# A change to a kernel

A Trainium2 kernel in Tile for eight cores. Each change is traced through the code before it is run; then its result is given, and at the end why.

## The inputs

From the reference program:

~~~python
D_MODEL = 1024
BATCH = 1
SEQ = 512
DEPTH = 4
N_MIXERS = 4
EPS = 1e-6
D_FF = 2816
FFN_CONV = 3
D_RNN = 1280
LRU_BLOCKS = 10
LRU_BLK = D_RNN // LRU_BLOCKS
LRU_CONV = 4
LRU_C = 8.0
D_INNER = 2 * D_MODEL
SSD_HEAD_DIM = 64
SSD_HEADS = D_INNER // SSD_HEAD_DIM
SSD_GROUPS = 4
SSD_HPG = SSD_HEADS // SSD_GROUPS
SSD_STATE = 128
SSD_CONV = 4
SSD_CHUNK = 128
SSD_GN = SSD_GROUPS * SSD_STATE
SSD_CONV_DIM = D_INNER + 2 * SSD_GN
SSD_IN = D_INNER + SSD_CONV_DIM + SSD_HEADS
SWA_HEAD_DIM = 64
SWA_Q_HEADS = D_MODEL // SWA_HEAD_DIM
SWA_KV_HEADS = 4
SWA_GQA = SWA_Q_HEADS // SWA_KV_HEADS
SWA_IN = (SWA_Q_HEADS + 2 * SWA_KV_HEADS) * SWA_HEAD_DIM
WINDOW = 128
SWA_BLOCK = 128
ROPE_THETA = 500000.0
ROT_DIM = SWA_HEAD_DIM // 4
HGRN_EXPAND = 128
HGRN_HEADS = D_MODEL // HGRN_EXPAND
HGRN_DK = HGRN_EXPAND
HGRN_DV = D_MODEL // HGRN_HEADS
HGRN_FD = HGRN_HEADS * HGRN_DK
HGRN_IN = 2 * HGRN_FD + 2 * D_MODEL
HGRN_CHUNK = 64
N_LRU = (DEPTH + 3) // 4
~~~

The reference program's inputs, by name, type and shape, before any split over the cores:

~~~text
x: bfloat16 [1, 512, 1024]
mix_norm: bfloat16 [4, 1024]
ffn_norm: bfloat16 [4, 1024]
ffn_w_up: bfloat16 [4, 1024, 5632]
ffn_conv_w: bfloat16 [4, 3, 5632]
ffn_conv_b: bfloat16 [4, 5632]
ffn_w_down: bfloat16 [4, 2816, 1024]
lru_w_in: bfloat16 [1, 1024, 2560]
lru_conv_w: bfloat16 [1, 4, 1280]
lru_conv_b: bfloat16 [1, 1280]
lru_w_gate: bfloat16 [1, 10, 128, 256]
lru_b_gate: bfloat16 [1, 10, 256]
lru_lambda: bfloat16 [1, 1280]
lru_w_out: bfloat16 [1, 1280, 1024]
ssd_w_in: bfloat16 [1, 1024, 5152]
ssd_conv_w: bfloat16 [1, 4, 3072]
ssd_conv_b: bfloat16 [1, 3072]
ssd_dt_bias: bfloat16 [1, 32]
ssd_a_log: bfloat16 [1, 32]
ssd_d: bfloat16 [1, 32]
ssd_norm: bfloat16 [1, 2048]
ssd_w_out: bfloat16 [1, 2048, 1024]
swa_w_in: bfloat16 [1, 1024, 1536]
swa_q_norm: bfloat16 [1, 64]
swa_k_norm: bfloat16 [1, 64]
swa_sinks: bfloat16 [1, 16]
swa_w_out: bfloat16 [1, 1024, 1024]
hgrn_w_in: bfloat16 [1, 1024, 4096]
hgrn_norm: bfloat16 [1, 128]
hgrn_w_out: bfloat16 [1, 1024, 1024]
hgrn_lower_bounds: bfloat16 [4, 1024]
~~~

## The kernel

This version passes the check below. Parts that the changes do not touch are left out, as marked.

~~~python
import math
import ml_dtypes
import numpy as np
import concourse.bass as bass
from concourse import mybir
ALL = ("core_a", "core_b", "hbm")
F32 = mybir.dt.float32
BF = mybir.dt.bfloat16
H16 = mybir.dt.float16
ACT = mybir.ActivationFunctionType
ALU = mybir.AluOpType
AX = mybir.AxisListType
EPS = 1e-6
HALO = 4
MANUAL = {mybir.EngineType.PE}
A2A, AG = 3.2, 2.9
LAG = 2
def input_shard_spec():
    return {
        "ffn_w_down": (None, ALL, None),
        "ssd_w_out": (None, ALL, None),
        "swa_w_out": (None, ALL, None),
        "hgrn_w_out": (None, ALL, None),
    }
def _tables():
# ... lines 26 to 46 left out
    fl["scanone"] = np.tile((np.arange(256) % 64 != 0).astype(np.float64)[None, :], (128, 1))
# ... lines 48 to 61 left out
def kernel(tc, ins, outs):
    nc = tc.nc
    tables = [(nc.inline_tensor(a, name=f"tab{i}_np"), a.shape[1], off) for i, (a, off) in enumerate(_tables())]
    NS = 2
    import contextlib
    es = contextlib.ExitStack()
    with es:
        def pool(name, bufs, **kw):
            return es.enter_context(tc.tile_pool(name=name, bufs=bufs, **kw))
        const = pool("const", 1)
        wpool = pool("w", 1)
        work = pool("work", 2)
        small = pool("small", 3)
        psA = pool("psA", 4, space=bass.MemoryType.PSUM)
        psB = pool("psB", 2, space=bass.MemoryType.PSUM)
        psC = pool("psC", 2, space=bass.MemoryType.PSUM)
        pid = nc.sync.partition_id()
# ... lines 79 to 83 left out
        warm = const.tile([128, 1], F32, name="warm")
        nc.vector.memset(warm[:], 1.0)
        nc.scalar.activation(warm[:], warm[:], ACT.Ln)
        tabs = [const.tile([128, n], F32 if i in (0, 3) else BF, name=f"tab{i}") for i, (_, n, _) in enumerate(tables)]
        for i in (1, 0):
            nc.scalar.dma_start(out=tabs[i][:], in_=tables[i][0][:, :])
        xres = [const.tile([128, 256], F32, name=f"xres{h}") for h in range(NS)]
        xin = const.tile([32, NS, 1024], BF, name="xin")
# ... lines 92 to 94 left out
        PN = const.tile([64, 128], BF, name="PN")
        nc.scalar.dma_start(out=PN[0:32, :], in_=ins["mix_norm"].rearrange("l (b p) -> (l b) p", p=128))
        nc.scalar.dma_start(out=PN[32:64, :], in_=ins["ffn_norm"].rearrange("l (b p) -> (l b) p", p=128))
        PL = const.tile([16, 128], BF, name="PL")
# ... lines 99 to 107 left out
        def wtile(name, shape, tag=None, bufs=1):
            return wpool.tile(shape, BF, name=name, tag=tag or name, bufs=bufs)
        def kview(ap):
            return ap.rearrange("(b p) c -> p b c", p=128)
# ... lines 112 to 124 left out
        PF = const.tile([16, 704], BF, name="PF")
# ... lines 126 to 131 left out
        PS = const.tile([27, 128], BF, name="PS")
# ... lines 133 to 146 left out
        brow = const.tile([128, 160], BF, name="brow")
# ... lines 148 to 151 left out
        nc.sync.dma_start(out=brow[:, 12:14], in_=ins["swa_sinks"][0, bass.ds(pid * 2, 2)].partition_broadcast(128))
        nc.sync.dma_start(out=brow[:, 16:80], in_=ins["swa_q_norm"][0, :].partition_broadcast(128))
        nc.sync.dma_start(out=brow[:, 80:144], in_=ins["swa_k_norm"][0, :].partition_broadcast(128))
        selrow = const.tile([128, 8], F32, name="selrow")
        selt = nc.inline_tensor(
            np.ascontiguousarray(
                (np.arange(8)[:, None] // 2 == np.arange(8)[None, :] // 2).astype(np.float32) / 512.0
            ),
            name="seltab",
        )
        nc.sync.dma_start(out=selrow[:], in_=selt[bass.ds(pid, 1), :].rearrange("o c -> (o c)").partition_broadcast(128))
        for i in (2, 3):
            nc.sync.dma_start(out=tabs[i][:], in_=tables[i][0][:, :])
        w_up, w_dn = [None] * 4, [None] * 4
        W = {}
# ... lines 167 to 169 left out
            def a():
                w_up[l] = wtile(f"w_up{l}", [128, 8, 704], "w_up", 2)
                w_dn[l] = wtile(f"w_dn{l}", [128, 3, 1024], "w_dn", 2)
                return [
                    (w_up[l][:, :, 0:352], wu[:, :, bass.ds(pid * 352, 352)]),
                    (w_dn[l][0:96, 2, :], wd[256:352, :]),
                ]
            def b():
                return [
                    (w_up[l][:, :, 352:704], wu[:, :, bass.ds(pid * 352 + 2816, 352)]),
                    (w_dn[l][:, 0:2, :], wd[0:256, :].rearrange("(b p) c -> p b c", p=128)),
                ]
# ... lines 182 to 185 left out
        def ssd_a():
            W["ssdc"] = t = wtile("w_ssdc", [128, 8, 512], "w_in", 2)
            return [
                (t[:, :, 0:256], sw[:, :, bass.ds(pid * 256 + 2048, 256)]),
                (t[:, :, 256:384], sw[:, :, bass.ds(g2 * 128 + 4096, 128)]),
                (t[:, :, 384:512], sw[:, :, bass.ds(g2 * 128 + 4608, 128)]),
            ]
        def ssd_b():
            W["ssdz"] = t = wtile("w_ssdz", [128, 8, 260], "w_z")
            W["ssdo"] = o = wtile("w_ssdo", [128, 2, 1024], "w_o", 2)
            return [
                (t[:, :, 0:256], sw[:, :, bass.ds(pid * 256, 256)]),
                (t[:, :, 256:260], sw[:, :, bass.ds(pid * 4 + 5120, 4)]),
                (o[:], ins["ssd_w_out"][0].rearrange("(b p) c -> p b c", p=128)),
            ]
        def swa_a():
            W["swa"] = t = wtile("w_swa", [128, 8, 256], "w_z")
            return [
                (t[:, :, 0:128], aw[:, :, bass.ds(pid * 128, 128)]),
                (t[:, :, 128:192], aw[:, :, bass.ds(g2 * 64 + 1024, 64)]),
            ]
        def swa_b():
            W["swao"] = o = wtile("w_swao", [128, 1, 1024], "w_o", 2)
            return [
                (W["swa"][:, :, 192:256], aw[:, :, bass.ds(g2 * 64 + 1280, 64)]),
                (o[:, 0, :], ins["swa_w_out"][0]),
            ]
        def hgrn_p(j):
            return (W["hg"][:, :, 128 * j : 128 * j + 128], hw[:, :, bass.ds(pid * 128 + 1024 * j, 128)])
        def hgrn_a():
            W["hg"] = wtile("w_hg", [128, 8, 512], "w_in", 2)
            return [hgrn_p(2), hgrn_p(3)]
        def hgrn_b():
            W["hgo"] = o = wtile("w_hgo", [128, 1, 1024], "w_o", 2)
            return [hgrn_p(1), hgrn_p(0), (o[:, 0, :], ins["hgrn_w_out"][0])]
        groups = [None, ffn_groups(0), (ssd_a, ssd_b), ffn_groups(1), (swa_a, swa_b), ffn_groups(2), (hgrn_a, hgrn_b), ffn_groups(3)]
        parts = {}
        def order(later, earlier, cls):
            tc.add_manual_dep(
                later.ins, earlier.ins.name, mybir.DependencyInfo(cls, mybir.DependencyReason.DATA), reason="pace"
            )
        def load(s, part, after, sl=None):
            if s > 7:
                return
            if (s, part) not in parts:
                parts[s, part] = groups[s][part]()
            todo = parts[s, part]
            todo = todo if sl is None else todo[0:1] if sl == 0 else todo[1:]
            for dst, src in todo:
                d = nc.sync.dma_start(out=dst, in_=src)
                if after is not None:
                    order(d, after, mybir.DependencyClass.Sync)
        def tb(nm):
            for t, (_, _, off) in zip(tabs, tables):
                if nm in off:
                    return t[:, off[nm][0] : off[nm][0] + off[nm][1]]
        identb, sel = tb("ident"), tb("sel")
        ident = const.tile([128, 128], H16, name="ident")
        nc.vector.tensor_copy(out=ident[:], in_=identb)
        mhalf = const.tile([128, 4], F32, name="mhalf")
        nc.vector.memset(mhalf[:], -0.5)
        ones256 = const.tile([128, 256], BF, name="ones256")
        nc.gpsimd.memset(ones256[:], 1.0)
        for h in range(NS):
            ps = psC.tile([128, 256], F32, name="psx", tag="c")
# ... lines 251 to 256 left out
        def rows_to_cols(P, n, name):
            t = const.tile([128, n], F32, name=name)
            tp = psC.tile([128, n], BF, name="tp", tag="c")
            nc.tensor.transpose(tp[:], P[:], identb[0:n, 0:n])
            nc.vector.tensor_copy(out=t[:], in_=tp[:])
            return t
        prmN = rows_to_cols(PN, 64, "prmN")
        def diags(name, cols, eng):
            t = work.tile([128, len(cols), 128], BF, name=name, tag="dg", bufs=2)
            for i, c in enumerate(cols):
                if eng is nc.vector:
                    nc.vector.tensor_scalar(t[:, i, :], identb, c, None, ALU.mult)
                else:
                    nc.gpsimd.tensor_tensor(out=t[:, i, :], in0=identb, in1=c.to_broadcast([128, 128]), op=ALU.mult)
            return t
        prmF = const.tile([128, 6, 16], F32, name="prmF")
        hc = const.tile([128, 8], F32, name="hc")
        Aneg = const.tile([128, 4], F32, name="Aneg")
        bro = const.tile([128, 160], F32, name="bro")
        qkw = const.tile([128, 3, 64], F32, name="qkw")
        C = {}
        def setup_ffn():
            nc.vector.memset(prmF[:], 0.0)
            tp = psC.tile([128, 6, 16], BF, name="tpF", tag="c")
            for b in range(2):
                for m in range(3):
                    n = 128 if m < 2 else 96
                    c = 352 * b + 128 * m
                    nc.tensor.transpose(tp[:n, 3 * b + m, :], PF[:, c : c + n], identb[0:16, 0:16])
            for b in range(2):
                nc.vector.tensor_copy(out=prmF[:, 3 * b : 3 * b + 2, :], in_=tp[:, 3 * b : 3 * b + 2, :])
                nc.vector.tensor_copy(out=prmF[0:96, 3 * b + 2, :], in_=tp[0:96, 3 * b + 2, :])
        def setup_late():
# ... lines 290 to 297 left out
            hb = const.tile([128, 8], F32, name="hb")
# ... lines 299 to 310 left out
        HT = [const.tile([128, 8, 512], H16, name=f"HT{i}") for i in range(2)]
        AB = [const.tile([128, 2, HALO + 512], H16, name=f"AB{i}") for i in range(6)]
        for t in AB:
            nc.gpsimd.memset(t[:, :, 0:HALO], 0.0)
        NR = 2
        rcv = [const.tile([128, 8, 256], H16, name=f"rcv{i}") for i in range(NR)]
        ssq_all = [const.tile([128, 8, 2], F32, name=f"ssqall{h}") for h in range(2)]
        fin = [HT[0][:, :, 256 * h : 256 * h + 256].bitcast(BF) for h in range(2)]
        shared = [t[:] for t in HT + rcv + ssq_all]
        cc = es.enter_context(
            tc.collective(replica_groups=[list(range(8))], shared_outs=shared, sems=2 * 8 * NS + 4 * NS)
        )
        nsem = [0]
        def sem():
            nsem[0] += 1
            return cc.sems[nsem[0] - 1]
        def norm_send(gcol, h, dst, gate=None, first=False):
            junk = work.tile([128, 256], BF, name="junk")
            ss = small.tile([128, 1], F32, name="ss")
            if first:
                sqx = work.tile([128, 256], F32, name="sqx", tag="acc1")
# ... lines 332 to 336 left out
            st = psC.tile([128, 1], F32, name="st", tag="c")
            nc.tensor.matmul(st[:], lhsT=tb("gsum"), rhs=ss[:], start=True, stop=True)
            ms = small.tile([128, 1], F32, name="ms")
            nc.vector.tensor_scalar(ms[:], st[:], EPS, None, ALU.add)
            rs = small.tile([128, 1], F32, name="rs")
            nc.gpsimd.tensor_tensor(out=rs[:], in0=ms[:], in1=mhalf[:, 0:1], op=ALU.pow)
            hb_ = work.tile([128, 256], H16, name="hbn")
            nc.vector.tensor_scalar(hb_[:], xres[h][:], rs[:], None, ALU.mult)
            yield 0.1, 1.5
            tp = psC.tile([128, 2, 128], H16, name="tpn", tag="c")
            for c in range(2):
                nc.tensor.transpose(tp[:, c, :], hb_[:, 128 * c : 128 * c + 128], ident[:])
            hs = work.tile([128, 8, 32], H16, name="hs")
# ... lines 350 to 358 left out
            inc = cc.remote_dma_broadcast_einops(o, hs[:], remote_sem=s, repeat="R p b f -> S p b (R f)")
            cc.wait_inc(s, inc, acquire=[o])
            if gate is not None:
                gate(last)
        def rr(gens):
            gens = list(gens)
            while gens:
                pe, lat = 0.0, 0.0
                for g in list(gens):
                    try:
                        p_, l_ = next(g)
                        pe, lat = pe + p_, max(lat, l_)
                    except StopIteration:
                        gens.remove(g)
                yield pe, lat
        def out_proj(kt, h):
            part = work.tile([128, 4, 2, 256], H16, name="part")
            for t in range(2):
                for n in range(2):
                    ps = psB.tile([128, 512], F32, name="pso", tag="b")
                    for i, (l, r) in enumerate(kt):
                        nc.tensor.matmul(
                            ps[:], lhsT=l[:, t::2], rhs=r[:, 512 * n : 512 * n + 512],
                            start=i == 0, stop=i == len(kt) - 1,
                        )
                    o = part[:, 2 * n : 2 * n + 2, t, :]
                    i_ = ps[:].rearrange("p (a b) -> p a b", a=2)
                    if n == 0:
                        nc.scalar.copy(out=o, in_=i_)
                    else:
                        nc.vector.tensor_copy(out=o, in_=i_)
                yield 0.3 * len(kt), 0.1
            r = rcv[h]
            s = sem()
            inc = cc.remote_dma_broadcast_einops(
                r[:], part[:].rearrange("p q t f -> p (q t f)"), remote_sem=s,
                rearrange="R (S a) (j f) -> S (j a) R f", sizes=dict(j=8),
            )
            cc.wait_inc(s, inc, acquire=[r[:]])
            return r
        def reduce_in(r, h):
            ps = psC.tile([128, 256], F32, name="psr", tag="c")
            for i in range(8):
                nc.tensor.matmul(ps[:], lhsT=ident[:], rhs=r[:, i, :], start=i == 0, stop=i == 7)
            return nc.vector.tensor_tensor(out=xres[h][:], in0=ps[:], in1=xres[h][:], op=ALU.add)
        def proj(ps, w, c0, m, src, h):
            for b in range(8):
                nc.tensor.matmul(
                    ps, lhsT=w[:, b, c0 : c0 + m], rhs=src[:, b, 256 * h : 256 * h + 256], start=b == 0, stop=b == 7
                )
        def proj_tok(ps, w, c0, n, src, tok):
            for b in range(8):
                nc.tensor.matmul(
                    ps, lhsT=src[:, b, tok : tok + 128], rhs=w[:, b, c0 : c0 + n], start=b == 0, stop=b == 7
                )
        def conv(ps, dg, nt, ab, h, bias=None, m=128):
            o = HALO + 256 * h - (nt - 1)
            for j in range(nt):
                nc.tensor.matmul(
                    ps, lhsT=dg[:m, j, :m], rhs=ab[:m, o + j : o + j + 256], start=j == 0, stop=j == nt - 1 and bias is None
                )
            if bias is not None:
                nc.tensor.matmul(ps, lhsT=bias, rhs=ones256[:], start=False, stop=True)
        def abh(i, h, m=128):
            return AB[i][:m, :, HALO + 256 * h : HALO + 256 * h + 256]
        def ffn_diags(l):
            return diags("dgF", [prmF[:, 3 * b + m, 3 * l + j : 3 * l + j + 1] for m in range(3) for b in range(2) for j in range(3)], nc.gpsimd)
        def ffn(l, h, src, dg):
            y = work.tile([128, 3, 256], H16, name="ffy")
            def up(m):
                n = 128 if m < 2 else 96
                ps = psA.tile([128, 2, 256], F32, name="psu", tag="a")
                for b in range(2):
                    proj(ps[:n, b, :], w_up[l], 352 * b + 128 * m, n, src, h)
                if m == 1:
                    nc.vector.tensor_copy(out=abh(3 + m, h, n), in_=ps[:n])
                else:
                    nc.scalar.copy(out=abh(3 + m, h, n), in_=ps[:n])
            def act(m):
                n = 128 if m < 2 else 96
                pv = psA.tile([128, 2, 256], F32, name="psv", tag="a")
                for b in (1, 0):
                    conv(pv[:n, b, :], dg[:, 6 * m + 3 * b : 6 * m + 3 * b + 3, :], 3, AB[3 + m][:, b, :], h, m=n)
                t = work.tile([128, 256], H16, name="th")
                nc.scalar.activation(t[:n], pv[:n, 1, :], ACT.Silu, bias=prmF[:n, 3 + m, 12 + l : 13 + l])
                nc.vector.scalar_tensor_tensor(
                    out=y[:n, m, :], in0=pv[:n, 0, :], scalar=prmF[:n, m, 12 + l : 13 + l], in1=t[:n],
                    op0=ALU.add, op1=ALU.mult,
                )
            up(0)
            yield 2.0, 0.0
            up(1)
            yield 2.0, 0.0
            act(0)
            yield 0.8, 0.0
            up(2)
            yield 2.0, 0.0
            act(1)
            yield 0.8, 0.0
            act(2)
            yield 0.8, 1.2
            return [(y[: (128 if m < 2 else 96), m, :], w_dn[l][: (128 if m < 2 else 96), m, :]) for m in range(3)]
        lru_state = const.tile([128, 2], F32, name="lst")
        def lru(h, src, dg):
            y = work.tile([128, 2, 256], H16, name="lruy")
            px = psA.tile([128, 2, 256], F32, name="psu", tag="a")
# ... lines 465 to 468 left out
            pgt = psA.tile([128, 2, 256], F32, name="psu", tag="a")
# ... lines 470 to 472 left out
            pv = psA.tile([128, 2, 256], F32, name="psv", tag="a")
            for s in range(2):
                conv(pv[:, s, :], dg[:, 7 * s : 7 * s + 4, :], 4, AB[0][:, s, :], h, bias=dg[:, 7 * s + 4, :])
            xc = work.tile([128, 2, 256], H16, name="xc", tag="h1")
# ... lines 477 to 479 left out
            for s in range(2):
                pg = psA.tile([128, 2, 256], F32, name="psv", tag="a")
# ... lines 482 to 486 left out
                t = work.tile([128, 2, 256], F32, name=f"tr{s}", tag="tr")
                nc.scalar.activation(t[:], pg[:], ACT.Tanh, scale=0.5)
                tr.append(t)
            a = work.tile([128, 2, 256], F32, name="la_", tag="w1")
            m = work.tile([128, 2, 256], F32, name="lm_", tag="w2")
# ... lines 492 to 495 left out
            sq = work.tile([128, 2, 256], F32, name="sq", tag="w3")
# ... lines 497 to 500 left out
            xg = work.tile([128, 2, 256], H16, name="xg", tag="h2")
# ... lines 502 to 505 left out
            ms = work.tile([128, 2, 256], H16, name="lms", tag="h3")
            nc.scalar.activation(ms[:], m[:], ACT.Sqrt, scale=-1.0, bias=1.0)
            w = work.tile([128, 2, 256], H16, name="lw_", tag="h4")
# ... lines 509 to 513 left out
            hs = work.tile([128, 2, 256], H16, name="lhs", tag="h5")
# ... lines 515 to 524 left out
        Sst = const.tile([128, 256], F32, name="Sst")
        nc.gpsimd.memset(Sst[:], 0.0)
        def ssd_diags():
            p = C["prmS"]
            return diags(
                "dgS", [p[:, c : c + 1] for i in range(4) for c in (4 * i, 4 * i + 1, 4 * i + 2, 4 * i + 3, 16 + i)], nc.gpsimd
            )
        def ssd(h, src, dg):
            w_ssdc, w_ssdz, w_ssdo = W["ssdc"], W["ssdz"], W["ssdo"]
            U, negU, Lst, ones, ssdmask = C["U"], C["negU"], C["Lst"], C["ones"], C["ssdmask"]
            xs = work.tile([128, 4, 256], H16, name="ssdx", tag="A")
            def up(q):
                ps = psA.tile([128, 2, 256], F32, name="psu", tag="a")
                for i in range(2):
                    proj(ps[:, i, :], w_ssdc, 256 * q + 128 * i, 128, src, h)
                if q == 0:
                    nc.vector.tensor_copy(out=abh(q, h), in_=ps[:])
                else:
                    nc.scalar.copy(out=abh(q, h), in_=ps[:])
            def cv(q):
                pv = psA.tile([128, 2, 256], F32, name="psv", tag="a")
                for i in range(2):
                    u = 5 * (2 * q + i)
                    conv(pv[:, i, :], dg[:, u : u + 4, :], 4, AB[q][:, i, :], h, bias=dg[:, u + 4, :])
                nc.scalar.activation(xs[:, 2 * q : 2 * q + 2, :], pv[:], ACT.Silu)
# ... lines 550 to 556 left out
            ssq = work.tile([128, 2], F32, name="ssq")
            gy = work.tile([128, 2, 256], F32, name="gy", tag="B")
            def hb4(ap):
                return ap.unsqueeze(2).to_broadcast([128, 4, 64])
            def gates(c):
                pz = psA.tile([128, 512], F32, name="psu", tag="a")
                proj_tok(pz[:, 0:260], w_ssdz, 0, 260, src, 256 * h + 128 * c)
                zt = work.tile([128, 256], F32, name="zt", tag="acc1")
                nc.scalar.activation(zt[:], pz[:, 0:256], ACT.Silu)
                dr = small.tile([128, 4], F32, name="dr")
                nc.vector.tensor_tensor(out=dr[:], in0=pz[:, 256:260], in1=bro[:, 0:4], op=ALU.add)
                return zt, dr
            def chunk(c, zt, dr):
                ch = slice(128 * c, 128 * c + 128)
                ab = small.tile([128, 4], F32, name="ab")
                nc.vector.scalar_tensor_tensor(out=ab[:], in0=dr[:], scalar=-1.0, in1=dr[:], op0=ALU.mult, op1=ALU.max)
                nc.scalar.activation(ab[:], ab[:], ACT.Exp, scale=-1.0)
                nc.scalar.activation(ab[:], ab[:], ACT.Ln, bias=1.0)
                dt = small.tile([128, 4], F32, name="dt")
                nc.vector.scalar_tensor_tensor(out=dt[:], in0=dr[:], scalar=0.0, in1=ab[:], op0=ALU.max, op1=ALU.add)
                dtA = small.tile([128, 4], H16, name="dtA")
                nc.vector.tensor_tensor(out=dtA[:], in0=dt[:], in1=Aneg[:], op=ALU.mult)
                dtAb = work.tile([128, 4, 128], H16, name="dtAb", tag="w1")
                nc.vector.tensor_copy(out=dtAb[:], in_=dtA[:].unsqueeze(2).to_broadcast([128, 4, 128]))
                tp = psC.tile([128, 3, 128], H16, name="tps", tag="c")
                for i in range(3):
                    nc.tensor.transpose(tp[:, i, :], xs[:, i, ch], ident[:])
                Xt = work.tile([128, 3, 128], H16, name="Xt", tag="h1")
                nc.vector.tensor_copy(out=Xt[:], in_=tp[:])
                yield 0.3, 2.0
                sg = psA.tile([128, 4, 128], F32, name="psu", tag="a")
# ... lines 588 to 593 left out
                cb = psC.tile([128, 128], F32, name="cb", tag="c")
                nc.tensor.matmul(cb[:], lhsT=xs[:, 2, ch], rhs=xs[:, 3, ch], start=True, stop=True)
                pc3 = psB.tile([128, 3, 4], F32, name="pc3", tag="b")
                nc.tensor.matmul(pc3[:, 0, :], lhsT=U, rhs=dtA[:], start=True, stop=True)
                nc.tensor.matmul(pc3[:, 1, :], lhsT=Lst, rhs=dtA[:], start=True, stop=True)
                nc.tensor.matmul(pc3[:, 2, :], lhsT=ones, rhs=dtA[:], start=True, stop=True)
                LT = work.tile([128, 4, 128], F32, name="LT", tag="tr")
                nc.scalar.activation(LT[:], sg[:], ACT.Exp)
                e3 = small.tile([128, 3, 4], F32, name="e3")
                nc.scalar.activation(e3[:], pc3[:], ACT.Exp)
                Xh = Xt[:, 0:2, :].rearrange("p a (b c) -> p (a b) c", c=64)
                xdt = work.tile([128, 4, 64], H16, name="xdt", tag="h2")
                nc.vector.tensor_tensor(out=xdt[:], in0=Xh, in1=hb4(dt[:]), op=ALU.mult)
                xd = work.tile([128, 4, 64], H16, name="xd", tag="h3")
                nc.gpsimd.tensor_tensor(out=xd[:], in0=Xh, in1=hb4(bro[:, 8:12]), op=ALU.mult)
                G = work.tile([128, 4, 128], H16, name="G", tag="w2")
# ... lines 610 to 612 left out
                xw = work.tile([128, 4, 64], H16, name="xw", tag="h4")
                nc.vector.tensor_tensor(out=xw[:], in0=xdt[:], in1=hb4(e3[:, 1, :]), op=ALU.mult)
                yield 0.8, 1.8
                sn = psB.tile([128, 4, 64], F32, name="sn", tag="b")
                nc.tensor.matmul(sn[:], lhsT=Xt[:, 2, :], rhs=xw[:], start=True, stop=True)
                Sb = work.tile([128, 256], H16, name="Sb", tag="Sb")
                nc.vector.tensor_copy(out=Sb[:], in_=Sst[:])
                yy = psA.tile([128, 2, 4, 64], F32, name="yy", tag="a")
# ... lines 621 to 627 left out
                yv = work.tile([128, 4, 64], F32, name="yv", tag="w3")
                nc.vector.tensor_tensor(out=yv[:], in0=yy[:, 0], in1=hb4(e3[:, 0, :]), op=ALU.mult)
                nc.vector.tensor_tensor(out=yv[:], in0=yy[:, 1], in1=yv[:], op=ALU.add)
                nc.vector.tensor_tensor(
                    out=gy[:, c, :], in0=yv[:].rearrange("p a b -> p (a b)"), in1=zt[:], op=ALU.mult
                )
                junk = work.tile([128, 256], BF, name="junk")
                nc.scalar.activation(junk[:], gy[:, c, :], ACT.Square, accum_out=ssq[:, c : c + 1])
            zd = []
            for c in range(2):
                zd.append(gates(c))
                yield 1.1, 0.0
            yield from rr([chunk(c, *zd[c]) for c in range(2)])
            s = sem()
            o = ssq_all[h]
            inc = cc.remote_dma_broadcast_einops(o[:], ssq[:], remote_sem=s, repeat="R p c -> S p R c")
            cc.wait_inc(s, inc, acquire=[o[:]])
            yield 0.0, 5.0
            pr = small.tile([128, 2, 8], F32, name="pr")
            nc.vector.tensor_tensor(
                out=pr[:], in0=o[:].rearrange("p r c -> p c r"),
                in1=selrow[:].unsqueeze(1).to_broadcast([128, 2, 8]), op=ALU.mult,
            )
            rs = small.tile([128, 2], F32, name="rs2")
            nc.vector.tensor_reduce(out=rs[:], in_=pr[:], axis=AX.X, op=ALU.add)
            nc.vector.tensor_scalar(rs[:], rs[:], EPS, None, ALU.add)
            nc.gpsimd.tensor_tensor(out=rs[:], in0=rs[:], in1=mhalf[:, 0:2], op=ALU.pow)
            y = work.tile([128, 2, 256], H16, name="ssdy", tag="C")
            yield 0.0, 2.0
            for c in range(2):
                yn = work.tile([128, 256], H16, name="yn", tag="h5")
                nc.vector.tensor_scalar(yn[:], gy[:, c, :], rs[:, c : c + 1], None, ALU.mult)
                tp = psC.tile([128, 2, 128], H16, name="tps", tag="c")
                for i in range(2):
                    nc.tensor.transpose(tp[:, i, :], yn[:, 128 * i : 128 * i + 128], ident[:])
                for i in range(2):
                    nc.scalar.activation(
                        y[:, i, 128 * c : 128 * c + 128], tp[:, i, :], ACT.Copy, scale=C["prmS"][:, 20 + i : 21 + i]
                    )
            yield 0.6, 0.8
            return [(y[:, i, :], w_ssdo[:, i, :]) for i in range(2)]
        KT = const.tile([64, 128 * 5], H16, name="KT")
        VV = const.tile([128, 5, 64], H16, name="VV")
# ... lines 671 to 673 left out
        def swa(h, src, dg):
            w_swa, w_swao, swamask, swamask0 = W["swa"], W["swao"], C["swamask"], C["swamask0"]
            y = work.tile([128, 256], H16, name="sway", tag="yb")
            def chunk(c):
                b = 2 * h + c
                pq = psA.tile([128, 512], F32, name="psu", tag="a")
# ... lines 680 to 682 left out
                sq = work.tile([128, 3, 64], F32, name="sq3", tag="acc0")
                nc.scalar.activation(sq[:], qk, ACT.Square)
                ms = small.tile([128, 3], F32, name="ms3")
# ... lines 686 to 688 left out
                qn = work.tile([128, 3, 64], F32, name="qn", tag="acc1")
                nc.vector.tensor_tensor(out=qn[:], in0=qk, in1=ms[:].unsqueeze(2).to_broadcast([128, 3, 64]), op=ALU.mult)
                nc.vector.tensor_tensor(out=qn[:], in0=qn[:], in1=qkw[:], op=ALU.mult)
                qr = work.tile([128, 3, 64], H16, name="qr")
# ... lines 693 to 695 left out
                r1 = small.tile([128, 3, 16], F32, name="r1")
                r2 = small.tile([128, 3, 16], F32, name="r2")
# ... lines 698 to 705 left out
                tp = psC.tile([64, 3, 128], H16, name="tps3", tag="c")
                for i in range(3):
                    nc.tensor.transpose(tp[:, i, :], qr[:, i, :], ident[:])
                qT = work.tile([64, 2, 128], H16, name="qT")
                nc.scalar.copy(out=qT[:], in_=tp[:, 0:2, :])
                nc.vector.tensor_copy(out=KT[:, 128 * (b + 1) : 128 * (b + 2)], in_=tp[:, 2, :])
                sc = psA.tile([128, 2, 256], F32, name="psu", tag="a")
# ... lines 713 to 721 left out
                mx = small.tile([128, 2], F32, name="mx")
                nc.vector.tensor_reduce(out=mx[:], in_=sc[:], axis=AX.X, op=ALU.max)
                nc.vector.tensor_tensor(out=mx[:], in0=mx[:], in1=sink, op=ALU.max)
                esk = small.tile([128, 2], F32, name="esk", tag="mx2")
                nc.vector.tensor_tensor(out=esk[:], in0=sink, in1=mx[:], op=ALU.subtract)
                nc.vector.tensor_scalar(mx[:], mx[:], -1.0, None, ALU.mult)
                pe = work.tile([128, 2, 256], F32, name="pe", tag="tr")
                den = small.tile([128, 2], F32, name="den")
# ... lines 730 to 736 left out
                pb = work.tile([128, 2, 256], H16, name="pb", tag="w1")
# ... lines 738 to 740 left out
                tq = psC.tile([128, 4, 128], H16, name="tpq", tag="c")
# ... lines 742 to 744 left out
                pT = work.tile([128, 4, 128], H16, name="pT", tag="w2")
                nc.vector.tensor_copy(out=pT[:], in_=tq[:])
                yield 0.3, 0.6
                po = psC.tile([128, 128], F32, name="po", tag="c")
# ... lines 749 to 758 left out
        km = const.tile([128, 4, 4, 64], BF, name="hkm")
        nc.gpsimd.memset(km[:], 0.0)
        Hst = const.tile([128, 128], F32, name="Hst")
        nc.gpsimd.memset(Hst[:], 0.0)
        CAP = 1e17
        def hgrn(h, src, dg):
            w_hg, w_hgo = W["hg"], W["hgo"]
            qk = work.tile([128, 2, 256], F32, name="hqk", tag="A")
            q, kk = qk[:, 0, :], qk[:, 1, :]
            mix = work.tile([128, 4, 256], H16, name="hmix", tag="B")
            v, sg = (mix[:, i, :].rearrange("p (c d) -> p c d", c=2) for i in range(2))
            qe, ke = mix[:, 2, :], mix[:, 3, :]
            for c in range(2):
                pv = psA.tile([128, 512], F32, name="psu", tag="a")
# ... lines 773 to 776 left out
            pq = psA.tile([128, 2, 256], F32, name="psu", tag="a")
            proj(pq[:, 1, :], w_hg, 128, 128, src, h)
            proj(pq[:, 0, :], w_hg, 0, 128, src, h)
            t = work.tile([128, 256], F32, name="hth", tag="th")
            nc.scalar.activation(t[:], pq[:, 1, :], ACT.Tanh, scale=0.5)
            nc.scalar.activation(q, pq[:, 0, :], ACT.Copy, scale=128.0 ** -0.5)
            f = work.tile([128, 256], F32, name="hf", tag="acc0")
# ... lines 784 to 787 left out
            cum = work.tile([128, 256], F32, name="hcum", tag="acc1")
# ... lines 789 to 793 left out
            e1 = work.tile([128, 256], F32, name="he1", tag="w2")
            nc.scalar.activation(e1[:], cum[:], ACT.Exp)
            nc.vector.tensor_tensor(out=qe, in0=e1[:], in1=q, op=ALU.mult)
            et = small.tile([128, 4], F32, name="het")
            nc.vector.tensor_copy(out=et[:], in_=e1[:].rearrange("p (c s) -> p c s", s=64)[:, :, 63])
            d2 = work.tile([128, 4, 64], F32, name="hd2", tag="w1")
# ... lines 800 to 805 left out
            d3 = work.tile([128, 16, 16], F32, name="hd3", tag="w3")
# ... lines 807 to 811 left out
            qm = work.tile([128, 256], BF, name="hqm", tag="hqm")
# ... lines 813 to 817 left out
            for i in range(4):
                n = 16 * (i + 1)
                d = work.tile([128, 4, 64], F32, name="hd4", tag="w3")
# ... lines 821 to 829 left out
            at = psC.tile([128, 2, 64], F32, name="hat", tag="c")
# ... lines 831 to 837 left out
            am = work.tile([128, 2, 64], H16, name="ham", tag="h4")
# ... lines 839 to 841 left out
            tk = psC.tile([128, 2, 128], H16, name="tps", tag="c")
            for c in range(2):
                nc.tensor.transpose(tk[:, c, :], ke[:, 128 * c : 128 * c + 128], ident[:])
            kt = work.tile([128, 2, 128], H16, name="hkt", tag="h2")
            nc.vector.tensor_copy(out=kt[:], in_=tk[:])
            yield 1.2, 0.8
            po = psA.tile([128, 2, 128], F32, name="hpo", tag="a")
            for c in range(4):
                r = slice(64 * (c % 2), 64 * (c % 2) + 64)
                Sb = work.tile([128, 128], H16, name="hSb", tag="Sb")
                nc.vector.tensor_copy(out=Sb[:], in_=Hst[:])
                nc.tensor.matmul(po[r, c // 2, :], lhsT=qe[:, 64 * c : 64 * c + 64], rhs=Sb[:], start=True, stop=False)
                nc.tensor.matmul(po[r, c // 2, :], lhsT=am[r, c // 2, :], rhs=v[r, c // 2, :], start=False, stop=True)
                ds = psC.tile([128, 128], F32, name="hds", tag="c")
                nc.tensor.matmul(ds[:], lhsT=kt[r, c // 2, :], rhs=v[r, c // 2, :], start=True, stop=True)
                nc.vector.scalar_tensor_tensor(
                    out=Hst[:], in0=Hst[:], scalar=et[:, c : c + 1], in1=ds[:], op0=ALU.mult, op1=ALU.add
                )
                yield 0.3, 0.5
            ss = small.tile([128, 2], F32, name="hss")
            o = work.tile([128, 2, 128], F32, name="ho", tag="C")
            nc.scalar.copy(out=o[:], in_=po[:])
            junk = work.tile([128, 256], BF, name="junk")
# ... lines 865 to 868 left out
            y = work.tile([128, 256], H16, name="hy", tag="yb")
            yn = work.tile([128, 2, 128], H16, name="hyn", tag="h3")
            yield 0.0, 1.8
            tp = psC.tile([128, 2, 128], H16, name="tps", tag="c")
# ... lines 873 to 887 left out
        lk = const.tile([128, 2], F32, name="lk")
        la = const.tile([128, 2], F32, name="la")
        lb_ = const.tile([128, 2], F32, name="lb_")
# ... lines 891 to 904 left out
        def setup(n):
            if n == 0:
                setup_ffn()
                dgs[1] = ffn_diags(0)
            elif n == 1:
                setup_late()
                dgs[2] = ssd_diags()
            elif n in (2, 4, 6):
                dgs[n + 1] = ffn_diags(n // 2)
        def compute(n, h):
            l, sub = n // 2, n % 2
            kt = yield from (mixers[l](h, HT[sub], dgs.get(n)) if sub == 0 else ffn(l, h, HT[sub], dgs[n]))
            if h == 0:
                setup(n)
            r = yield from out_proj(kt, h)
            yield 0.0, A2A
            return r
        def finish(n, h, r):
            l, sub = n // 2, n % 2
            C["add"] = a = reduce_in(r, h)
            tgt = (n + 1, 1) if h == 0 else (n + 2, 0)
            load(*tgt, a, 0)
            if n == 7:
                ob = work.tile([128, 256], BF, name="ob", tag="junk")
                nc.vector.tensor_copy(out=ob[:], in_=xres[h][:])
                s = sem()
                inc = cc.remote_dma_broadcast_einops(fin[h], ob[:], remote_sem=s, repeat="R p f -> S p R f")
                cc.wait_inc(s, inc, acquire=[fin[h]])
                return
            yield from norm_send(
                32 + 8 * l if sub == 0 else 8 * (l + 1), h, HT[1 - sub], gate=lambda i: load(*tgt, i, 1)
            )
            yield 0.25, AG
        def stream(h):
            for n in range(8):
                r = yield from compute(n, h)
                yield from finish(n, h, r)
# ... lines 942 to 967 left out
~~~

## The check

Each version is built for the chip and then run in the instruction-level simulator with its race detector on. The run must end, and the outputs must be finite and agree with the reference within bounds. A version can fail by a data race, a semaphore race, a deadlock, NaN or inf, wrong values, a read of memory that it has not written, or a refusal by the build. The simulator fills memory that was never written with NaN and refuses most reads of bytes that still belong to an earlier tile. Tile gives a tile its slot at its first write; tiles of one tag take their slots in the order in which the code first writes them, while other ready work may be reordered; a deadlock over slots is found when the kernel is built.

## Change 1, to the kernel above

~~~diff
--- before.py
+++ after.py
@@ -152,14 +152,6 @@
         nc.sync.dma_start(out=brow[:, 12:14], in_=ins["swa_sinks"][0, bass.ds(pid * 2, 2)].partition_broadcast(128))
         nc.sync.dma_start(out=brow[:, 16:80], in_=ins["swa_q_norm"][0, :].partition_broadcast(128))
         nc.sync.dma_start(out=brow[:, 80:144], in_=ins["swa_k_norm"][0, :].partition_broadcast(128))
-        selrow = const.tile([128, 8], F32, name="selrow")
-        selt = nc.inline_tensor(
-            np.ascontiguousarray(
-                (np.arange(8)[:, None] // 2 == np.arange(8)[None, :] // 2).astype(np.float32) / 512.0
-            ),
-            name="seltab",
-        )
-        nc.sync.dma_start(out=selrow[:], in_=selt[bass.ds(pid, 1), :].rearrange("o c -> (o c)").partition_broadcast(128))
         for i in (2, 3):
             nc.sync.dma_start(out=tabs[i][:], in_=tables[i][0][:, :])
         w_up, w_dn = [None] * 4, [None] * 4
@@ -313,10 +305,9 @@
         for t in AB:
             nc.gpsimd.memset(t[:, :, 0:HALO], 0.0)
         NR = 2
-        rcv = [const.tile([128, 8, 256], H16, name=f"rcv{i}") for i in range(NR)]
-        ssq_all = [const.tile([128, 8, 2], F32, name=f"ssqall{h}") for h in range(2)]
+        rcv = [const.tile([128, 8, 258], H16, name=f"rcv{i}") for i in range(NR)]
         fin = [HT[0][:, :, 256 * h : 256 * h + 256].bitcast(BF) for h in range(2)]
-        shared = [t[:] for t in HT + rcv + ssq_all]
+        shared = [t[:] for t in HT + rcv]
         cc = es.enter_context(
             tc.collective(replica_groups=[list(range(8))], shared_outs=shared, sems=2 * 8 * NS + 4 * NS)
         )
@@ -371,8 +362,14 @@
                     except StopIteration:
                         gens.remove(g)
                 yield pe, lat
-        def out_proj(kt, h):
-            part = work.tile([128, 4, 2, 256], H16, name="part")
+        def out_proj(kt, h, ssq=None):
+            nf = 256 if ssq is None else 258
+            part = work.tile([128, 4, 2, nf], H16, name="part")
+            if ssq is not None:
+                nc.gpsimd.tensor_copy(
+                    out=part[:, :, :, 256:258].bitcast(F32).rearrange("p q t o -> p q (t o)"),
+                    in_=ssq[:].unsqueeze(1).to_broadcast([128, 4, 2]),
+                )
             for t in range(2):
                 for n in range(2):
                     ps = psB.tile([128, 512], F32, name="pso", tag="b")
@@ -381,25 +378,37 @@
                             ps[:], lhsT=l[:, t::2], rhs=r[:, 512 * n : 512 * n + 512],
                             start=i == 0, stop=i == len(kt) - 1,
                         )
-                    o = part[:, 2 * n : 2 * n + 2, t, :]
+                    o = part[:, 2 * n : 2 * n + 2, t, 0:256]
                     i_ = ps[:].rearrange("p (a b) -> p a b", a=2)
                     if n == 0:
                         nc.scalar.copy(out=o, in_=i_)
                     else:
                         nc.vector.tensor_copy(out=o, in_=i_)
-                yield 0.3 * len(kt), 0.1
-            r = rcv[h]
+                    yield 0.3 * len(kt), 0.1
+            r = rcv[h][:, :, 0:nf]
             s = sem()
             inc = cc.remote_dma_broadcast_einops(
-                r[:], part[:].rearrange("p q t f -> p (q t f)"), remote_sem=s,
+                r, part[:].rearrange("p q t f -> p (q t f)"), remote_sem=s,
                 rearrange="R (S a) (j f) -> S (j a) R f", sizes=dict(j=8),
             )
-            cc.wait_inc(s, inc, acquire=[r[:]])
+            cc.wait_inc(s, inc, acquire=[r])
             return r
         def reduce_in(r, h):
             ps = psC.tile([128, 256], F32, name="psr", tag="c")
+            grouped = r.shape[2] == 258
+            if grouped:
+                q = r[:, :, 256:258].bitcast(F32).rearrange("p (g c) o -> p g (c o)", c=2)
+                rs = small.tile([128, 4], F32, name="rs4")
+                nc.vector.tensor_tensor(out=rs[:], in0=q[:, :, 0], in1=q[:, :, 1], op=ALU.add)
+                nc.vector.tensor_scalar(rs[:], rs[:], 1.0 / 512, EPS * 2.0**-12, ALU.mult, ALU.add)
+                nc.gpsimd.tensor_tensor(out=rs[:], in0=rs[:], in1=mhalf[:], op=ALU.pow)
+                dg = work.tile([128, 4, 128], H16, name="dgR", tag="w4")
+                for g in range(4):
+                    nc.vector.tensor_scalar(dg[:, g, :], ident[:], rs[:, g : g + 1], None, ALU.mult)
             for i in range(8):
-                nc.tensor.matmul(ps[:], lhsT=ident[:], rhs=r[:, i, :], start=i == 0, stop=i == 7)
+                nc.tensor.matmul(
+                    ps[:], lhsT=dg[:, i // 2, :] if grouped else ident[:], rhs=r[:, i, 0:256], start=i == 0, stop=i == 7
+                )
             return nc.vector.tensor_tensor(out=xres[h][:], in0=ps[:], in1=xres[h][:], op=ALU.add)
         def proj(ps, w, c0, m, src, h):
             for b in range(8):
@@ -554,30 +563,32 @@
             cv(0)
             cv(1)
             yield 2.6, 0.0
-            ssq = work.tile([128, 2], F32, name="ssq")
-            gy = work.tile([128, 2, 256], F32, name="gy", tag="B")
+            gy = work.tile([128, 2, 256], H16, name="gy", tag="B")
             def hb4(ap):
                 return ap.unsqueeze(2).to_broadcast([128, 4, 64])
+            dr = small.tile([128, 2, 4], F32, name="dr")
+            zs = []
             def gates(c):
                 pz = psA.tile([128, 512], F32, name="psu", tag="a")
                 proj_tok(pz[:, 0:260], w_ssdz, 0, 260, src, 256 * h + 128 * c)
                 zt = work.tile([128, 256], F32, name="zt", tag="acc1")
                 nc.scalar.activation(zt[:], pz[:, 0:256], ACT.Silu)
-                dr = small.tile([128, 4], F32, name="dr")
-                nc.vector.tensor_tensor(out=dr[:], in0=pz[:, 256:260], in1=bro[:, 0:4], op=ALU.add)
-                return zt, dr
-            def chunk(c, zt, dr):
-                ch = slice(128 * c, 128 * c + 128)
-                ab = small.tile([128, 4], F32, name="ab")
+                nc.vector.tensor_tensor(out=dr[:, c, :], in0=pz[:, 256:260], in1=bro[:, 0:4], op=ALU.add)
+                zs.append(zt)
+            def steps():
+                ab = small.tile([128, 2, 4], F32, name="ab")
                 nc.vector.scalar_tensor_tensor(out=ab[:], in0=dr[:], scalar=-1.0, in1=dr[:], op0=ALU.mult, op1=ALU.max)
                 nc.scalar.activation(ab[:], ab[:], ACT.Exp, scale=-1.0)
                 nc.scalar.activation(ab[:], ab[:], ACT.Ln, bias=1.0)
-                dt = small.tile([128, 4], F32, name="dt")
+                dt = small.tile([128, 2, 4], F32, name="dt")
                 nc.vector.scalar_tensor_tensor(out=dt[:], in0=dr[:], scalar=0.0, in1=ab[:], op0=ALU.max, op1=ALU.add)
-                dtA = small.tile([128, 4], H16, name="dtA")
-                nc.vector.tensor_tensor(out=dtA[:], in0=dt[:], in1=Aneg[:], op=ALU.mult)
+                dtA = small.tile([128, 2, 4], H16, name="dtA")
+                nc.vector.tensor_tensor(out=dtA[:], in0=dt[:], in1=Aneg[:].unsqueeze(1).to_broadcast([128, 2, 4]), op=ALU.mult)
+                return dt, dtA
+            def chunk(c, zt, dt, dtA):
+                ch = slice(128 * c, 128 * c + 128)
                 dtAb = work.tile([128, 4, 128], H16, name="dtAb", tag="w1")
-                nc.vector.tensor_copy(out=dtAb[:], in_=dtA[:].unsqueeze(2).to_broadcast([128, 4, 128]))
+                nc.vector.tensor_copy(out=dtAb[:], in_=dtA.unsqueeze(2).to_broadcast([128, 4, 128]))
                 tp = psC.tile([128, 3, 128], H16, name="tps", tag="c")
                 for i in range(3):
                     nc.tensor.transpose(tp[:, i, :], xs[:, i, ch], ident[:])
@@ -594,16 +605,16 @@
                 cb = psC.tile([128, 128], F32, name="cb", tag="c")
                 nc.tensor.matmul(cb[:], lhsT=xs[:, 2, ch], rhs=xs[:, 3, ch], start=True, stop=True)
                 pc3 = psB.tile([128, 3, 4], F32, name="pc3", tag="b")
-                nc.tensor.matmul(pc3[:, 0, :], lhsT=U, rhs=dtA[:], start=True, stop=True)
-                nc.tensor.matmul(pc3[:, 1, :], lhsT=Lst, rhs=dtA[:], start=True, stop=True)
-                nc.tensor.matmul(pc3[:, 2, :], lhsT=ones, rhs=dtA[:], start=True, stop=True)
+                nc.tensor.matmul(pc3[:, 0, :], lhsT=U, rhs=dtA, start=True, stop=True)
+                nc.tensor.matmul(pc3[:, 1, :], lhsT=Lst, rhs=dtA, start=True, stop=True)
+                nc.tensor.matmul(pc3[:, 2, :], lhsT=ones, rhs=dtA, start=True, stop=True)
                 LT = work.tile([128, 4, 128], F32, name="LT", tag="tr")
                 nc.scalar.activation(LT[:], sg[:], ACT.Exp)
                 e3 = small.tile([128, 3, 4], F32, name="e3")
                 nc.scalar.activation(e3[:], pc3[:], ACT.Exp)
                 Xh = Xt[:, 0:2, :].rearrange("p a (b c) -> p (a b) c", c=64)
                 xdt = work.tile([128, 4, 64], H16, name="xdt", tag="h2")
-                nc.vector.tensor_tensor(out=xdt[:], in0=Xh, in1=hb4(dt[:]), op=ALU.mult)
+                nc.vector.tensor_tensor(out=xdt[:], in0=Xh, in1=hb4(dt), op=ALU.mult)
                 xd = work.tile([128, 4, 64], H16, name="xd", tag="h3")
                 nc.gpsimd.tensor_tensor(out=xd[:], in0=Xh, in1=hb4(bro[:, 8:12]), op=ALU.mult)
                 G = work.tile([128, 4, 128], H16, name="G", tag="w2")
@@ -628,44 +639,34 @@
                 yv = work.tile([128, 4, 64], F32, name="yv", tag="w3")
                 nc.vector.tensor_tensor(out=yv[:], in0=yy[:, 0], in1=hb4(e3[:, 0, :]), op=ALU.mult)
                 nc.vector.tensor_tensor(out=yv[:], in0=yy[:, 1], in1=yv[:], op=ALU.add)
-                nc.vector.tensor_tensor(
-                    out=gy[:, c, :], in0=yv[:].rearrange("p a b -> p (a b)"), in1=zt[:], op=ALU.mult
-                )
-                junk = work.tile([128, 256], BF, name="junk")
-                nc.scalar.activation(junk[:], gy[:, c, :], ACT.Square, accum_out=ssq[:, c : c + 1])
-            zd = []
+                nc.vector.scalar_tensor_tensor(
+                    out=gy[:, c, :], in0=yv[:].rearrange("p a b -> p (a b)"), scalar=2.0**-6, in1=zt[:], op0=ALU.mult, op1=ALU.mult
+                )
             for c in range(2):
-                zd.append(gates(c))
+                gates(c)
                 yield 1.1, 0.0
-            yield from rr([chunk(c, *zd[c]) for c in range(2)])
-            s = sem()
-            o = ssq_all[h]
-            inc = cc.remote_dma_broadcast_einops(o[:], ssq[:], remote_sem=s, repeat="R p c -> S p R c")
-            cc.wait_inc(s, inc, acquire=[o[:]])
-            yield 0.0, 5.0
-            pr = small.tile([128, 2, 8], F32, name="pr")
-            nc.vector.tensor_tensor(
-                out=pr[:], in0=o[:].rearrange("p r c -> p c r"),
-                in1=selrow[:].unsqueeze(1).to_broadcast([128, 2, 8]), op=ALU.mult,
-            )
-            rs = small.tile([128, 2], F32, name="rs2")
-            nc.vector.tensor_reduce(out=rs[:], in_=pr[:], axis=AX.X, op=ALU.add)
-            nc.vector.tensor_scalar(rs[:], rs[:], EPS, None, ALU.add)
-            nc.gpsimd.tensor_tensor(out=rs[:], in0=rs[:], in1=mhalf[:, 0:2], op=ALU.pow)
+            dts, dtAs = steps()
+            yield from rr([chunk(c, zs[c], dts[:, c, :], dtAs[:, c, :]) for c in range(2)])
+            yield 0.0, 1.5
             y = work.tile([128, 2, 256], H16, name="ssdy", tag="C")
-            yield 0.0, 2.0
+            y2 = work.tile([128, 2, 256], BF, name="ssdy2", tag="hqm")
             for c in range(2):
-                yn = work.tile([128, 256], H16, name="yn", tag="h5")
-                nc.vector.tensor_scalar(yn[:], gy[:, c, :], rs[:, c : c + 1], None, ALU.mult)
                 tp = psC.tile([128, 2, 128], H16, name="tps", tag="c")
                 for i in range(2):
-                    nc.tensor.transpose(tp[:, i, :], yn[:, 128 * i : 128 * i + 128], ident[:])
+                    nc.tensor.transpose(tp[:, i, :], gy[:, c, 128 * i : 128 * i + 128], ident[:])
                 for i in range(2):
-                    nc.scalar.activation(
-                        y[:, i, 128 * c : 128 * c + 128], tp[:, i, :], ACT.Copy, scale=C["prmS"][:, 20 + i : 21 + i]
+                    nc.vector.tensor_scalar(
+                        y[:, i, 128 * c : 128 * c + 128], tp[:, i, :], C["prmS"][:, 20 + i : 21 + i], None, ALU.mult
                     )
-            yield 0.6, 0.8
-            return [(y[:, i, :], w_ssdo[:, i, :]) for i in range(2)]
+                nc.scalar.activation(y2[:, :, 128 * c : 128 * c + 128], tp[:], ACT.Square)
+            yield 0.6, 0.7
+            q2 = psC.tile([128, 2], F32, name="q2", tag="c")
+            for t in range(2):
+                for i in range(2):
+                    nc.tensor.matmul(q2[:, t : t + 1], lhsT=y2[:, i, t::2], rhs=ones256[:, 0:1], start=i == 0, stop=i == 1)
+            ssq = work.tile([128, 2], F32, name="ssq")
+            nc.vector.tensor_copy(out=ssq[:], in_=q2[:])
+            return [(y[:, i, :], w_ssdo[:, i, :]) for i in range(2)], ssq
         KT = const.tile([64, 128 * 5], H16, name="KT")
         VV = const.tile([128, 5, 64], H16, name="VV")
         nc.gpsimd.memset(KT[:, 0:128], 0.0)
@@ -845,19 +846,22 @@
             kt = work.tile([128, 2, 128], H16, name="hkt", tag="h2")
             nc.vector.tensor_copy(out=kt[:], in_=tk[:])
             yield 1.2, 0.8
+            ds = [psA.tile([128, 2, 128], F32, name=f"hds{p}", tag="a") for p in range(2)]
+            for c in range(4):
+                r = slice(64 * (c % 2), 64 * (c % 2) + 64)
+                nc.tensor.matmul(ds[c % 2][:, c // 2, :], lhsT=kt[r, c // 2, :], rhs=v[r, c // 2, :], start=True, stop=True)
+            Sb = work.tile([128, 4, 128], H16, name="hSb", tag="w4")
+            for c in range(4):
+                nc.scalar.copy(out=Sb[:, c, :], in_=Hst[:])
+                nc.vector.scalar_tensor_tensor(
+                    out=Hst[:], in0=Hst[:], scalar=et[:, c : c + 1], in1=ds[c % 2][:, c // 2, :], op0=ALU.mult, op1=ALU.add
+                )
+            yield 0.3, 2.2
             po = psA.tile([128, 2, 128], F32, name="hpo", tag="a")
             for c in range(4):
                 r = slice(64 * (c % 2), 64 * (c % 2) + 64)
-                Sb = work.tile([128, 128], H16, name="hSb", tag="Sb")
-                nc.vector.tensor_copy(out=Sb[:], in_=Hst[:])
-                nc.tensor.matmul(po[r, c // 2, :], lhsT=qe[:, 64 * c : 64 * c + 64], rhs=Sb[:], start=True, stop=False)
+                nc.tensor.matmul(po[r, c // 2, :], lhsT=qe[:, 64 * c : 64 * c + 64], rhs=Sb[:, c, :], start=True, stop=False)
                 nc.tensor.matmul(po[r, c // 2, :], lhsT=am[r, c // 2, :], rhs=v[r, c // 2, :], start=False, stop=True)
-                ds = psC.tile([128, 128], F32, name="hds", tag="c")
-                nc.tensor.matmul(ds[:], lhsT=kt[r, c // 2, :], rhs=v[r, c // 2, :], start=True, stop=True)
-                nc.vector.scalar_tensor_tensor(
-                    out=Hst[:], in0=Hst[:], scalar=et[:, c : c + 1], in1=ds[:], op0=ALU.mult, op1=ALU.add
-                )
-                yield 0.3, 0.5
             ss = small.tile([128, 2], F32, name="hss")
             o = work.tile([128, 2, 128], F32, name="ho", tag="C")
             nc.scalar.copy(out=o[:], in_=po[:])
@@ -916,8 +920,9 @@
             kt = yield from (mixers[l](h, HT[sub], dgs.get(n)) if sub == 0 else ffn(l, h, HT[sub], dgs[n]))
             if h == 0:
                 setup(n)
-            r = yield from out_proj(kt, h)
-            yield 0.0, A2A
+            kt, ssq = kt if isinstance(kt, tuple) else (kt, None)
+            r = yield from out_proj(kt, h, ssq)
+            yield 0.0, A2A if ssq is None else A2A + 2.0
             return r
         def finish(n, h, r):
             l, sub = n // 2, n % 2
~~~

### Trace

1. The diff's hunks, in order.
 - `selrow` and its table go.
 - `rcv` becomes `[128, 8, 258]` H16; `ssq_all` leaves `shared`.
 - `out_proj` gains `ssq`, `nf`, a GpSimd copy into columns 256:258 of `part`, and a yield per `n`; `r` becomes a slice.
 - `reduce_in` gains a grouped path: `rs4`, `dgR` (new tag `w4`), and a diagonal stationary operand.
 - `ssd`: `gy` is H16 scaled by 2^-6; `dr`, `ab`, `dt`, `dtA` cover both chunks; the exchange goes; `y2` (tag `hqm`) and `q2` (psC) arrive; the return is a tuple.
 - `hgrn`: two `ds` tiles in psA, `hSb` of `[128, 4, 128]` on `w4`.
 - `compute` unpacks the tuple.

2. Removed names. `selrow` and `ssq_all` had their printed readers in the removed exchange, whose `sem()` and `wait_inc` go together. Semaphores supplied: 2·8·2 + 4·2 = 40. Remaining: 16 for `out_proj`, 2 for `fin`, and one per `norm_send`, 2·7 in `finish` plus any initial ones, which are left out. The demand falls by two, so the index cannot newly pass the end.

3. Does the packed word land on fp32 alignment? A `part` row is 258·2 = 516 bytes and column 256 is at byte 512; both divide by 4. In fp32 units `t` steps 129 and `q` steps 258, giving an output `[128, 4, 2]`. The source is `ssq` `[128, 2]` broadcast over `q`. Both are SBUF and fp32, so GpSimd may do it. The folded `o` has size 1. Whether the builder's `bitcast` accepts a strided slice is not printed; geometrically each pair of halves is one whole word. With `nf` = 256 no copy happens and the evacuations fill the tile; with 258, the two kinds of write fill every byte before the send.

4. Does each token meet its own sum? `(j f)` with j = 8 makes j = (q, t) and f = 258. Destination core S takes source partitions 16S..16S+15, placed at partition 16j + a. Partition 0 of core 0 holds pair 0, q = 0, t = 0; partition 16 holds t = 1; partition 127 holds a = 15, q = 3, t = 1. Source partition p holds tokens 2p + t, since `lhsT=l[:, t::2]`. `q2[:, t]` uses `y2[:, i, t::2]`, the same tokens. The sum arrives beside the rows it belongs to.

5. Grouping and scale. `q` becomes `[128, 4, 2]` with sources 2g and 2g+1, as the removed table did with `// 2` and `/ 512`. `gy` carries 2^-6, so the squares carry 2^-12, and the added constant is `EPS * 2.0**-12`. Thus rs = 64/sqrt(ms + EPS), at most 64/0.001 = 64000, below fp16's 65504, so `dgR` stays finite. The weight from `prmS` enters `y` only; `y2` squares the unweighted `tp`, as the old sum did. Multiplying by rs after the projection is linear per token and group, and matmul i uses `dg[:, i // 2, :]`. Values agree up to rounding; bf16 squares averaged over 512 terms move the norm little.

6. PSUM for `q2`. Four matmuls: t = 0 start, stop; t = 1 start, stop. The second start clears the bank's bits after group 0 has closed, and no later matmul adds to column 0. Both operands are BF, with 128 rows and 128 columns. The Trainium skill's PSUM page says `first_mm` clears bits and not data, so column 0 survives. The Vector and Scalar reads of one `tp` bank get their order from Tile's bank tracking.

7. Are the fp32 bits damaged in an H16 transfer? The remote DMA has H16 on both sides, so no cast occurs and raw bytes move. Some halves will look like fp16 NaN. No engine reads columns 256:258 as H16: the matmuls take `r[:, i, 0:256]`, and the other read is the F32 view. A simulator inspecting DMA payloads for finiteness would object; nothing printed shows that, so this stays a residual risk.

8. Could a sender overwrite `rcv[h]` too early? Step n+1's send on a stream follows its all-gather from every core. Each core's all-gather send derives from `xres`, added from `ps`, which needs `dg`, hence the read of columns 256:258. Both reads precede it. The lost SSD exchange is not needed: `HT[1-sub]` is rewritten only after the all-to-all wait, which needs every core's `part`, itself derived from all of that core's earlier reads of that half. The next `rcv` write has `nf` = 256 and leaves the tail alone.

9. The `hgrn` hoist. c = 0 writes `ds[0][:, 0]` from rows 0..63; c = 1 writes `ds[1][:, 0]` from rows 64..127; c = 2 and 3 return to the same banks with the same row tiles. No two row tiles share a `ds` bank. `Sb[:, c, :]` copies `Hst` before update c, and Tile orders the Scalar read before the Vector write; c = 3 uses the state after three updates, as before. In `po`, neighbours across c use partitions 0..63 then 64..127, separate quadrants. The inner pair qe (rows 0..127) then am accumulates in one quadrant range as in the earlier order, and shares row groups, so the Trainium skill's in-order matmul completion applies.

10. Slots. psA has four: `ds0` and `ds1` are written without a yield between, and freed by the four updates, which need no later psA tile; `po` follows. `w4` has two: `dgR` is freed by eight matmuls into a psC tile whose first write follows the diagonals; `hSb` is freed by the `po` matmuls, which need one psA slot. No cycle of waits forms between the two kinds. `zs` keeps two `acc1` tiles through the chunks, just as `zd` did. `dr` is one tile per call rather than two, with bufs 3.

11. First reads. `dr[:, 0]` and `dr[:, 1]` are both written by `gates` before `steps()`. `gy[:, c]` is complete when `rr` ends. `ssq` is written whole before GpSimd reads it. `mhalf` is `[128, 4]`, matching `rs4`. Lines 588 to 593, 610 to 612 and 621 to 627 of `chunk` are left out; their use of `dt` or `dtA` cannot be checked, though slices index like tiles.

12. Space. `w4` adds 2·1024 bytes; `hqm` grows by 2·512; `rcv` and `part` by 128 together; `selrow` and `ssq_all` return 160. Growth is about 3 KiB, and the full total cannot be formed from the printed lines.

13. Weighing. No ordering, indexing or scaling fault follows from the printed code. The riskiest new access is the F32 view of `r[:, :, 256:258]`; it is closed by the `part` copy filling those words and by `wait_inc(s, inc, acquire=[r])` with `nf` = 258. The remaining doubts are a refusal of the strided `bitcast`, a finiteness check on the payload, and space. The forecast is a pass.

Verdict before the run: it passes the check (chance of passing: 75 in 100).

### Result

The version produced NaN or inf.

~~~text
concourse.bass_interp.WorkerFailure: Worker process crashed during simulation: 1 (exit code 1), 2 (exit code 1), 3 (exit code 1), 4 (exit code 1), 5 (exit code 1), 6 (exit code 1), 7 (exit code 1), 8 (exit code 1)
Worker 1 raised bass_rust.NonfiniteError: part_1340 has 4 nan elements, 0.012112403100775194%
(The other workers' errors are in this exception's `raised`, and on stderr.)
~~~

## Trying a fix

Step 7 named this risk. Four NaNs at 0.012112403% give 33024 elements, 16 partitions × 4·2·258 of `part_1340`: four fit one `ssq` word copied over q, one half read as fp16. The H16 payload must hold finite numbers, so each sum travels as two H16 values.

~~~diff
--- before.py
+++ after.py
@@ -368,6 +368,6 @@
             if ssq is not None:
                 nc.gpsimd.tensor_copy(
-                    out=part[:, :, :, 256:258].bitcast(F32).rearrange("p q t o -> p q (t o)"),
-                    in_=ssq[:].unsqueeze(1).to_broadcast([128, 4, 2]),
+                    out=part[:, :, :, 256:258],
+                    in_=ssq[:].unsqueeze(1).to_broadcast([128, 4, 2, 2]),
                 )
             for t in range(2):
@@ -398,5 +398,9 @@
             grouped = r.shape[2] == 258
             if grouped:
-                q = r[:, :, 256:258].bitcast(F32).rearrange("p (g c) o -> p g (c o)", c=2)
+                s8 = small.tile([128, 8], F32, name="s8")
+                nc.vector.scalar_tensor_tensor(
+                    out=s8[:], in0=r[:, :, 257], scalar=2.0**-11, in1=r[:, :, 256], op0=ALU.mult, op1=ALU.add
+                )
+                q = s8[:].rearrange("p (g c) -> p g c", c=2)
                 rs = small.tile([128, 4], F32, name="rs4")
                 nc.vector.tensor_tensor(out=rs[:], in0=q[:, :, 0], in1=q[:, :, 1], op=ALU.add)
@@ -665,6 +669,9 @@
                 for i in range(2):
                     nc.tensor.matmul(q2[:, t : t + 1], lhsT=y2[:, i, t::2], rhs=ones256[:, 0:1], start=i == 0, stop=i == 1)
-            ssq = work.tile([128, 2], F32, name="ssq")
-            nc.vector.tensor_copy(out=ssq[:], in_=q2[:])
+            ssq = work.tile([128, 2, 2], H16, name="ssq")
+            nc.vector.tensor_copy(out=ssq[:, :, 0], in_=q2[:])
+            lo = small.tile([128, 2], F32, name="sqlo")
+            nc.vector.tensor_tensor(out=lo[:], in0=q2[:], in1=ssq[:, :, 0], op=ALU.subtract)
+            nc.vector.tensor_scalar(ssq[:, :, 1], lo[:], 2.0**11, None, ALU.mult)
             return [(y[:, i, :], w_ssdo[:, i, :]) for i in range(2)], ssq
         KT = const.tile([64, 128 * 5], H16, name="KT")
~~~

Column 256 carries the rounded sum and column 257 the rest times 2^11, both genuine H16 values; the receiver adds them in fp32, with absolute error far below `EPS * 2.0**-12` after the division. A sum above 65504 would still become inf, which needs a mean square near a million. Two small tags add little space. Numerical bounds and the later `hgrn` part, not reached so far, remain the main risks. Chance of passing: 84 in 100.

The patched version produced NaN or inf.

~~~text
concourse.bass_interp.WorkerFailure: Worker process crashed during simulation: 1 (exit code 1), 2 (exit code 1), 3 (exit code 1), 4 (exit code 1), 5 (exit code 1), 6 (exit code 1), 7 (exit code 1), 8 (exit code 1)
Worker 1 raised bass_rust.NonfiniteError: ssq_1319 has 255 nonfinite elements, 99.609375%
(The other workers' errors are in this exception's `raised`, and on stderr.)
~~~

### A second try, on top of the first

The first try's cause held, but its patch fell short: it gave the sum a format too narrow. 255 at 99.609375% means 256 elements, the `[128, 2]` view `ssq[:, :, 0]` that the subtraction reads. `tensor_copy` had rounded `q2` to H16, where anything above 65504 becomes inf. `q2` adds 256 squares of `gy`, so a root mean square of 16 there already reaches 65536; the forecast's bound was misjudged. In the first run each infinite sum would have put an fp16 NaN in the high half of its four copies, yet only four elements were NaN, so at most one of that slice's sums was infinite in fp32. The repair must cover the range: the square root over 32 stays below 32800 for any finite H16 `gy`. Its two parts keep small sums precise, and the receiver squares it.

~~~diff
--- before.py
+++ after.py
@@ -402,8 +402,9 @@
                     out=s8[:], in0=r[:, :, 257], scalar=2.0**-11, in1=r[:, :, 256], op0=ALU.mult, op1=ALU.add
                 )
+                nc.vector.tensor_tensor(out=s8[:], in0=s8[:], in1=s8[:], op=ALU.mult)
                 q = s8[:].rearrange("p (g c) -> p g c", c=2)
                 rs = small.tile([128, 4], F32, name="rs4")
                 nc.vector.tensor_tensor(out=rs[:], in0=q[:, :, 0], in1=q[:, :, 1], op=ALU.add)
-                nc.vector.tensor_scalar(rs[:], rs[:], 1.0 / 512, EPS * 2.0**-12, ALU.mult, ALU.add)
+                nc.vector.tensor_scalar(rs[:], rs[:], 2.0, EPS * 2.0**-12, ALU.mult, ALU.add)
                 nc.gpsimd.tensor_tensor(out=rs[:], in0=rs[:], in1=mhalf[:], op=ALU.pow)
                 dg = work.tile([128, 4, 128], H16, name="dgR", tag="w4")
@@ -670,7 +671,8 @@
                     nc.tensor.matmul(q2[:, t : t + 1], lhsT=y2[:, i, t::2], rhs=ones256[:, 0:1], start=i == 0, stop=i == 1)
             ssq = work.tile([128, 2, 2], H16, name="ssq")
-            nc.vector.tensor_copy(out=ssq[:, :, 0], in_=q2[:])
             lo = small.tile([128, 2], F32, name="sqlo")
-            nc.vector.tensor_tensor(out=lo[:], in0=q2[:], in1=ssq[:, :, 0], op=ALU.subtract)
+            nc.scalar.activation(lo[:], q2[:], ACT.Sqrt, scale=2.0**-10)
+            nc.vector.tensor_copy(out=ssq[:, :, 0], in_=lo[:])
+            nc.vector.tensor_tensor(out=lo[:], in0=lo[:], in1=ssq[:, :, 0], op=ALU.subtract)
             nc.vector.tensor_scalar(ssq[:, :, 1], lo[:], 2.0**11, None, ALU.mult)
             return [(y[:, i, :], w_ssdo[:, i, :]) for i in range(2)], ssq
~~~

The sent root is bounded by the H16 range of `gy`, and its rest times 2^11 also fits. Squaring gives each sum over 1024, so the factor 2.0 restores the division by 512. No tile is added. `Sqrt` already serves `lru`, and its error is small beside H16 rounding. Remaining risks are overflow of the projected `part` values now that sums are known to be large, numerical bounds, and the later `hgrn` part. Chance of passing: 80 in 100.

The patched version passed the check.

The run bears out both tries together; neither `Sqrt` nor the two-part code was tested alone, and the patched version was not run on a chip. The reported fault is cured, since every word of the payload is now a genuine, finite H16 number. Given up is the plain fp32 sum, for a root and several small instructions. "the forecast's bound was misjudged" is loose: the bound was right, its likelihood misjudged. The second message does not say whether `tensor_copy` or the subtraction met the inf. The first try's "absolute error far below `EPS * 2.0**-12` after the division" is true only of small sums: two H16 parts leave a relative error of up to about 2^-22, which at a sum of 60000 is near 3e-5 after the division by 512, against 2.4e-10. What stays small there is the relative error.

## Why change 1 failed

In a `rearrange` broadcast like this one the payload is tested in the dtype under which it is sent; the first message shows it. Before the change, `ssq` went out as F32 into the F32 tile `ssq_all`, so mantissa bits never stood as H16 values. The second rule is range: a finite fp32 sum of squares need not fit H16, though its scaled root does.

On a chip only the checker objects to the packed words: source and destination share a dtype, so the DMA would copy the bytes, and the receiver reads them back as F32 (not run).

The trace in hindsight. Step 7 reached the place and then let it go. It set the payload aside as "a residual risk" because no engine reads the columns as H16. It named a test of DMA payloads as well, but gave it little weight for want of a printed line, although the sending DMA is itself an H16 read of `part`.

The check as stated lists "NaN or inf" among the failures without limiting it to the outputs. A count would have shown how likely this was: about 1/32 per word, 32 words per slice, eight slices per send, several sends. A NaN pattern was nearly certain.

Step 13 repeated the error: it called the F32 view the riskiest access and closed it by who fills the words, and left the finiteness check, which was the real danger, as a remaining doubt beside a forecast of a pass. The scaling in step 5 and the layout in step 4 hold, and the patched version keeps both.

The first try's forecast named the overflow to inf and set it aside as needing "a mean square near a million". No printed line bounds `gy` that low, so the format had to be sized by what a finite H16 `gy` can produce.

To carry over. When fp32 words are packed into a 16-bit float tile through `bitcast`, check each later access, a DMA send included, for the dtype it declares. If it is the 16-bit one, count how often either half forms NaN or inf. If real 16-bit numbers are sent instead, bound them from the range of their inputs: a sum of squares may overflow where its scaled root fits.
